# A change to a kernel

A Trainium2 kernel in Tile. Each change is traced through the code before it is run; then its result is given, and at the end why.

## The inputs

From the reference program:

~~~python
D_MODEL = 1024
BATCH = 1
SEQ = 1024
DEPTH = 2
DEC_BATCH = 8
DEC_SEQ = 8
PAST_LEN = 1024
PAGE_SIZE = 128
N_META = 16
N_EVEN = (DEPTH + 1) // 2
N_ODD = DEPTH // 2
D_SSM = D_MODEL // 2
SSM_GROUP = 16
N_SSM_GROUPS = D_SSM // SSM_GROUP
SSM_STATE = 64
HEAD_DIM = 64
N_Q_HEADS = (D_MODEL // 2) // HEAD_DIM
N_KV_HEADS = 2
GQ = N_Q_HEADS // N_KV_HEADS
D_Q = N_Q_HEADS * HEAD_DIM
D_KV = N_KV_HEADS * HEAD_DIM
D_IN_MIX = D_SSM + D_Q + 2 * D_KV
D_OUT_MIX = D_SSM + D_Q
WINDOW = 128
BLOCK = 128
N_BUCKETS = 32
MAX_DISTANCE = 128
CONV_DIM = D_MODEL
CONV_WIDTH = 31
D_FF = 2816
FFN_CONV_WIDTH = 3
EPS = 1e-6
NEG_INF = -1e30
kernel_name = 'hybrid_s5_swa_conformer_decode_step'
_first_inputs = setup_inputs
_narrow_inputs = setup_inputs
~~~

The reference program's inputs, by name, type and shape:

~~~text
x_prompt: float32 [1, 1024, 1024]
x_sample: float32 [8, 8, 1024]
state_ssm_re: float32 [1, 8, 32, 64]
state_ssm_im: float32 [1, 8, 32, 64]
cache_swa_k: float32 [1, 8, 128, 2, 64]
cache_swa_v: float32 [1, 8, 128, 2, 64]
state_conv: float32 [1, 8, 30, 1024]
state_ffn: float32 [2, 8, 2, 2816]
meta_tokens: float32 [16, 1024]
g_mix: float32 [2, 1024]
g_ffn: float32 [2, 1024]
g_final: float32 [1024]
w_in_mix: float32 [1, 1024, 1280]
ssm_lambda_re: float32 [1, 32, 64]
ssm_lambda_im: float32 [1, 32, 64]
ssm_log_step: float32 [1, 32]
ssm_b_re: float32 [1, 32, 64, 16]
ssm_b_im: float32 [1, 32, 64, 16]
ssm_c_re: float32 [1, 32, 16, 64]
ssm_c_im: float32 [1, 32, 16, 64]
ssm_d: float32 [1, 512]
ssm_w_glu: float32 [1, 512, 512]
ssm_b_glu: float32 [1, 512]
rel_bias: float32 [32, 8]
attn_sinks: float32 [1, 8]
w_out_mix: float32 [1, 1024, 1024]
conv_w_pw1: float32 [1, 1024, 2048]
conv_w_dw: float32 [1, 31, 1024]
conv_b_dw: float32 [1, 1024]
conv_ln_g: float32 [1, 1024]
conv_ln_b: float32 [1, 1024]
conv_w_pw2: float32 [1, 1024, 1024]
ffn_w_up: float32 [2, 1024, 5632]
ffn_w_conv: float32 [2, 3, 2816]
ffn_b_conv: float32 [2, 2816]
ffn_w_down: float32 [2, 2816, 1024]
~~~

## The kernel

This version passes the check below. Parts that the changes do not touch are left out, as marked.

~~~python
import math
from contextlib import ExitStack
import numpy as np
import concourse.bass as bass
import concourse.tile as tile
from concourse import mybir
from concourse._compat import with_exitstack
from concourse.masks import make_identity
F32 = mybir.dt.float32
F32R = mybir.dt.float32r
AF = mybir.ActivationFunctionType
OP = mybir.AluOpType
AX = mybir.AxisListType
PSUM = bass.MemoryType.PSUM
DRAM = bass.MemoryType.DRAM
P = 128
D = 1024
KT = D // P
DFF = 2816
NF = DFF // P
NMETA = 16
SEQ = 1024
DB = 8
DT = 8
HD = 64
WIN = 128
CW = 31
EPS = 1e-6
NEG = -1e30
INMIX = 1280
NK = 138
NKP = 130
# ... lines 33 to 38 stand in the diff
        self.n = n
        self.c = n // 2
        self.np = np_
        self.col0 = col0
        self.toks = [0, 128, 256, 384, n - 128]
class Weights:
    def __init__(self, nk, dma):
        self.nk = nk
        self.dma = dma
        n = -(-nk // 4)
        size = -(-nk // n)
        self.cuts = [(i * size, min(size, nk - i * size)) for i in range(n)]
        self.parts = {}
    def tiles(self, k):
        for i, (k0, n) in enumerate(self.cuts):
            if k0 <= k < k0 + n:
                hi, lo = self.parts[i]
                return hi[:, k - k0, :], lo[:, k - k0, :]
class Pair:
    def __init__(self, a, b):
        self.units = [a, b]
class Unit:
    def __init__(self, w, act, s, epi):
        self.w = w
        self.act = act
        self.s = s
        self.epi = epi
def dap(t, off, dims):
    return bass.AP(tensor=t.tensor, offset=t.offset + off, ap=dims)
class Trunk:
    def __init__(self, ctx, tc, a, o, stop=None, dbg=None):
        self.ctx, self.tc, self.nc = ctx, tc, tc.nc
        self.a, self.o = a, o
        self.A = Stream("A", 528, 528, 0)
        self.B = Stream("B", 576, 512, 528)
        self.bg = []
        self.dbg = dbg or {}
    def pools(self):
        tc, ctx = self.tc, self.ctx
        mk = lambda name, bufs=1, **k: ctx.enter_context(
            tc.tile_pool(name=name, bufs=bufs, reuse_waits="tile", **k))
        self.dram = ctx.enter_context(tc.tile_pool(name="dram", bufs=1, space=DRAM))
        self.psu = ctx.enter_context(tc.tile_pool(name="psu", bufs=3, space=PSUM))
        self.psb = ctx.enter_context(tc.tile_pool(name="psb", bufs=2, space=PSUM))
        self.const = mk("const")
        self.xa = mk("xa")
        self.xb = mk("xb")
        self.act = mk("act")
        self.wraw = mk("wraw", NRAW)
        self.wsp = mk("wsp", NSPL)
# ... lines 89 to 98 left out
        self.xbD = f("xbD", [P, KT * 576])
        self.xaD = f("xaD", [P, KT * 528])
        self.bD = f("bD", [8, P, 384])
    def right(self, name, bufs=1):
# ... lines 103 to 105 left out
    def small(self, shape, name="sm"):
        return self.tiny.tile(shape, F32, tag="s", name=name, padded_shape=[P, 16])
    def bank(self, name="bk"):
        return self.psb.tile([P, 512], F32, tag="b", name=name)
    def xtile(self, s, k):
        return (self.xA if s is self.A else self.xB)[:, k, :]
    def actpair(self, kind, k, n, rows=P):
        hi = self.act.tile([P, 576], F32R, tag=f"{kind}{k}h", name=f"{kind}{k}h")
        lo = self.act.tile([P, 576], F32R, tag=f"{kind}{k}l", name=f"{kind}{k}l")
        return hi[:, :n], lo[:, :n]
    def split(self, src, hi, lo, scale=None):
        nc = self.nc
        if scale is None:
            nc.scalar.copy(hi, src)
            nc.vector.tensor_tensor(lo, src, hi.bitcast(F32), op=OP.subtract)
        else:
            nc.scalar.activation(hi, src, AF.Copy, bias=0.0, scale=scale)
            nc.vector.scalar_tensor_tensor(lo, src, scale, hi.bitcast(F32), op0=OP.mult, op1=OP.subtract)
    def wblock(self, w2d, r0, nk, c0):
        def dma(raw, k0, n):
            r = r0 + k0 * P
            self.nc.sync.dma_start(raw[:, :n, :], w2d[r:r + n * P, c0:c0 + P].rearrange("(k p) m -> p k m", p=P))
        return Weights(nk, dma)
    def wblock_q(self, j):
        w = self.a["w_in_mix"][0]
        def dma(raw, k0, n):
            for h in range(2):
                c0 = 512 + h * 256 + j * HD
                self.nc.sync.dma_start(raw[:, :n, h * HD:(h + 1) * HD],
                                       w[k0 * P:(k0 + n) * P, c0:c0 + HD].rearrange("(k p) m -> p k m", p=P))
        return Weights(KT, dma)
    def wblock_oattn(self, m):
        w = self.a["w_out_mix"][0]
        def dma(raw, k0, n):
# ... lines 140 to 144 left out
    def plan(self, items):
# ... lines 146 to 148 left out
        for it in items:
            for u in (it.units if isinstance(it, Pair) else [it] if isinstance(it, Unit) else []):
                if u.w is not last:
                    last = u.w
                    u.w.p0 = len(self.pieces)
                    self.pieces += [(u.w, i) for i in range(len(u.w.cuts))]
    def load_to(self, n):
        while self.nl < min(n, len(self.pieces)):
            w, i = self.pieces[self.nl]
            raw = self.wraw.tile([P, 4, P], F32, tag="raw", name="raw")
            self.raws[self.nl] = raw
            w.dma(raw, *w.cuts[i])
            self.nl += 1
    def split_to(self, n):
        while True:
            self.load_to(self.ns + NRAW)
            if self.ns >= min(n, len(self.pieces)):
                break
            w, i = self.pieces[self.ns]
            k = w.cuts[i][1]
            hi = self.wsp.tile([P, 4, P], F32R, tag="whi", name="whi")
            lo = self.wsp.tile([P, 4, P], F32R, tag="wlo", name="wlo")
            w.parts[i] = (hi, lo)
            self.split(self.raws.pop(self.ns)[:, :k, :], hi[:, :k, :], lo[:, :k, :])
            self.ns += 1
    def run(self, items):
        for it in items:
            if not isinstance(it, (Unit, Pair)):
                it()
                continue
            units = it.units if isinstance(it, Pair) else [it]
            self.split_to(units[0].w.p0 + NSPL)
            for u, ps in zip(units, self.mm(units)):
                u.epi(ps)
    def mm(self, units):
        nc = self.nc
        acts, out = [], []
        for u in units:
            acts.append(u.act() if callable(u.act) else u.act)
            while len(acts[-1]) < u.w.nk:
                self.pump()
            out.append(self.psu.tile([P, 2, 512], F32, tag="u", name="pu"))
        nk = units[0].w.nk
        for k in range(nk):
            for u, act, ps in zip(units, acts, out):
                c = u.s.c
                hi, lo = act[k]
                whi, wlo = u.w.tiles(k)
                for pi, (wt, xt) in enumerate(((whi, hi), (whi, lo), (wlo, hi))):
# ... lines 198 to 209 stand in the diff
                    next(ent[0])
                except StopIteration:
                    self.bg.remove(ent)
                    break
    def add_bg(self, gen, rate=1.0):
        self.bg.append([gen, rate, 0.0])
    def drain_bg(self):
        while self.bg:
            self.pump()
    def rstd(self, ssq, out):
        nc = self.nc
        n = ssq.shape[-1]
        v = self.small([P, n], "v")
        nc.vector.tensor_scalar(v, ssq, 1.0 / D, EPS, op0=OP.mult, op1=OP.add)
        y = self.small([P, n], "y0")
        nc.gpsimd.tensor_tensor(y, v, self.mhalf[:, :n], op=OP.pow)
        t = self.small([P, n], "nt")
        nc.vector.tensor_tensor(t, y, y, op=OP.mult)
        nc.vector.tensor_tensor(t, t, v, op=OP.mult)
        nc.vector.tensor_scalar(t, t, -0.5, 1.5, op0=OP.mult, op1=OP.add)
        nc.vector.tensor_tensor(out, y, t, op=OP.mult)
    def tok_sums(self, s, acc):
        nc = self.nc
# ... lines 233 to 239 stand in the diff
        nc = self.nc
        ps = self.psu.tile([P, 2, 512], F32, tag="u", name="psum_r")
        flat = ps.rearrange("p a b -> p (a b)")
        for t, off in enumerate(s.toks):
            lo = 512 if t == 4 else off
            hi = min(off + P, s.n)
            nc.tensor.matmul(flat[:, lo:hi], r[:, t:t + 1].to_broadcast([P, P]),
                             self.ident[:, lo - off:hi - off], start=True, stop=True)
        if not keep:
            return flat[:, :s.n]
        R = self.tr.tile([P, 576], F32, tag=f"acc{s.name}", name="Rk", bufs=1)[:, :s.n]
        nc.scalar.copy(R, flat[:, :s.n])
        return R
    def make_h(self, s, R, gcol, kind, k0=0, k1=KT):
        nc = self.nc
        out = []
        for k in range(k0, k1):
            hf = self.t_tile(s.n, "hf")
            nc.vector.scalar_tensor_tensor(hf, self.xtile(s, k), self.pt[:, gcol + k:gcol + k + 1], R,
                                           op0=OP.mult, op1=OP.mult)
            hi, lo = self.actpair(kind, k, s.n)
            self.split(hf, hi, lo)
            out.append((hi, lo))
        return out
    def sq_acc(self, s, m, st):
        nc = self.nc
        if m == 0:
            st["acc"] = self.tr.tile([P, 576], F32, tag=f"acc{s.name}", name="acc", bufs=1)[:, :s.n]
            nc.scalar.activation(st["acc"], self.xtile(s, m), AF.Square)
            return
# ... lines 270 to 282 stand in the diff
            x = self.xtile(s, m)
            nc.vector.tensor_tensor(x.rearrange("p (a b) -> p a b", a=2), ps[:, :, :s.c],
                                    x.rearrange("p (a b) -> p a b", a=2), op=OP.add)
            if st is not None:
                self.sq_acc(s, m, st)
        return epi
    def constants(self):
        nc, c = self.nc, self.const
        self.ident = c.tile([P, P], F32, name="ident", tag="ident")
        self.ones = c.tile([P, P], F32, name="ones", tag="ones")
        self.onesm = c.tile([P, P], F32, name="onesm", tag="onesm")
        self.mhalf = c.tile([P, 16], F32, name="mhalf", tag="mhalf")
        self.pt = c.tile([P, 512], F32, name="pt", tag="pt")
        self.hbglu = c.tile([P, 4], F32, name="hbglu", tag="hbglu")
        self.hlng = c.tile([P, 8], F32, name="hlng", tag="hlng")
        self.hlnb = c.tile([P, 8], F32, name="hlnb", tag="hlnb")
        self.fhist = c.tile([P, NF, 2], F32, name="fhist", tag="fhist")
        self.fst = c.tile([P, 396], F32, name="fstt", tag="fstt")
        self.fin = c.tile([P, DB, 2, NF], F32, name="fin", tag="fin")
        make_identity(nc, self.ident)
        nc.gpsimd.memset(self.ones, 1.0)
        nc.gpsimd.memset(self.mhalf, -0.5)
    def load_x(self, s):
        nc, a = self.nc, self.a
        xp, xs, meta = a["x_prompt"][0], a["x_sample"].rearrange("b t d -> (b t) d"), a["meta_tokens"]
        kind = "a" if s is self.A else "y"
        self.xrow = []
        for t in range(5):
            for hf in range(2):
                i = 2 * t + hf
                v = self.act.tile([P, 576], F32, tag=f"{kind}{i // 2}{'hl'[i % 2]}", name="xrow")[:, :512]
                cs = slice(512 * hf, 512 * hf + 512)
                if s is self.A and t == 0:
                    nc.sync.dma_start(v[0:NMETA], meta[:, cs])
                    nc.sync.dma_start(v[NMETA:P], xp[0:P - NMETA, cs])
                elif s is self.B and t == 4:
                    nc.sync.dma_start(v[0:64], xp[960:1024, cs])
                    nc.sync.dma_start(v[64:128], xs[:, cs])
                else:
                    r0 = s.col0 + s.toks[t] - NMETA
                    nc.sync.dma_start(v, xp[r0:r0 + P, cs])
                self.xrow.append(v)
    def take_x(self, s):
        nc = self.nc
        x = self.area(s)[:, :, :s.n]
        if s is self.A:
            self.xA = x
        else:
            self.xB = x
        rows = self.xrow
        ssq = self.const.tile([P, 2, 5], F32, name="ssq" + s.name, tag="ssq" + s.name)
        for t, off in enumerate(s.toks):
            lo = 512 if t == 4 else off
            hi = min(off + P, s.n)
            for hf in range(2):
# ... lines 338 to 344 left out
                (nc.vector.tensor_copy if hf else nc.scalar.copy)(
                    x[:, 4 * hf:4 * hf + 4, lo:hi], f[:, :, lo - off:hi - off])
                yield
        sm = self.small([P, 5], "ssum")
        nc.vector.tensor_tensor(sm, ssq[:, 0], ssq[:, 1], op=OP.add)
        r = self.small([P, 5], "r0")
        self.rstd(sm, r)
        yield
        R = self.bcast(s, r, True)
# ... lines 354 to 356 left out
        for k in range(KT):
            out += self.make_h(s, R, self.pc["g_mix"], "a" if s is self.A else "y", k, k + 1)
            yield
    def load_params(self):
        nc, a = self.nc, self.a
        rows = [("g_mix", 16), ("g_ffn", 16), ("g_final", 8), ("ssm_b_glu", 4), ("ssm_d", 4),
                ("ffn_b_conv", 44), ("conv_b_dw", 8), ("conv_ln_g", 8), ("conv_ln_b", 8),
                ("ffn_w_conv", 132), ("conv_w_dw", 248)]
        self.pc = {}
        st = self.t_tile(512, "pst").rearrange("p (t f) -> p t f", t=4)
        r = 0
        for i, (name, n) in enumerate(rows):
            self.pc[name] = r
# ... lines 370 to 377 left out
    def take_params(self):
        nc = self.nc
        r, pc = self.npar, self.pc
# ... lines 381 to 385 left out
        for t, n, w in ((self.hbglu, "ssm_b_glu", 4), (self.hlng, "conv_ln_g", 8), (self.hlnb, "conv_ln_b", 8)):
            nc.gpsimd.tensor_scalar(t, self.pt[:, pc[n]:pc[n] + w], 0.5, None, op0=OP.mult)
    def area(self, s):
        if s is self.A:
            return self.xa.tile([P, KT, 552], F32, name="xA", tag="xA")
        return self.xb.tile([P, KT, 576], F32, name="xB", tag="xB")
    def spill(self, s):
        t, d = (self.xA, self.xaD) if s is self.A else (self.xB, self.xbD)
        self.nc.sync.dma_start(d.rearrange("p (k n) -> p k n", k=KT), t)
    def reload(self, s):
        t = self.area(s)[:, :, :s.n]
        d = self.xaD if s is self.A else self.xbD
        for h in range(2):
            self.nc.sync.dma_start(t[:, 4 * h:4 * h + 4], d.rearrange("p (k n) -> p k n", k=KT)[:, 4 * h:4 * h + 4])
        if s is self.A:
            self.xA = t
        else:
            self.xB = t
# ... lines 404 to 437 left out
    def prep_loads2(self):
        nc, a, pp = self.nc, self.a, self.prep
        for ri, bn in enumerate(("ssm_b_re", "ssm_b_im")):
# ... lines 441 to 443 left out
        for ri, cnm in enumerate(("ssm_c_re", "ssm_c_im")):
# ... lines 445 to 497 left out
    def s5_prep(self):
# ... lines 499 to 569 left out
        for _ in range(3):
# ... lines 571 to 591 left out
        for j in range(4):
# ... lines 593 to 617 left out
            dcol = self.pc["ssm_d"] + j
# ... lines 619 to 648 left out
            f1 = lambda ri: ta[:, ri, g4, :].unsqueeze(2).to_broadcast([P, 4, 9, 16])
            f2 = lambda ri: tb[:, ri, g4, :].unsqueeze(3).to_broadcast([P, 4, 9, 16])
            self.cmul(G, tt[:, 0], tt[:, 1], f1(0), f1(1), f2(0), f2(1), t1_, t2_)
# ... lines 652 to 654 left out
    def s5_main(self, gA):
# ... lines 656 to 659 left out
        SB = self.area(self.B)
# ... lines 661 to 700 left out
        def stage2(i):
            T, X, H = t_(i), x_(i), h_(i)
            g0 = 2 * i
            for ri in range(2):
                for gl in range(2):
                    V.tensor_tensor_scan(X[:, ri, gl], self.r8[:, g0 + gl:g0 + gl + 1].to_broadcast([P, NKP]),
# ... lines 707 to 710 left out
            hr, hi = H[:, 0, :, 1:NKP + 1], H[:, 1, :, 1:NKP + 1]
# ... lines 712 to 714 left out
            V.tensor_tensor(hi, co, X[:, 1], op=OP.mult)
            V.tensor_tensor(t1, si, X[:, 1], op=OP.mult)
            V.tensor_tensor(hi, hi, t2, op=OP.add)
            V.tensor_tensor(hr, hr, t1, op=OP.subtract)
            nc.scalar.copy(self.hf[:, :, g0:g0 + 2], H[:, :, :, NKP])
            for ri in range(2):
                nc.scalar.copy(H[:, ri, :, NKP:NK], self.h0[:, ri, :, g0:g0 + 2].rearrange("p b g -> p g b"))
# ... lines 722 to 776 left out
        for ri, (ps_, pp_) in enumerate((("ssm_re_s", "ssm_re_p"), ("ssm_im_s", "ssm_im_p"))):
            nc.sync.dma_start(dap(self.o[ps_], 0, [[P, P], [1, P]]), so[:, ri * P:(ri + 1) * P])
            nc.sync.dma_start(dap(self.o[pp_], 0, [[P, 16], [1, P]]), so[:16, 256 + ri * P:256 + (ri + 1) * P])
    def s5_gelu(self, s, j, kind, k0, out):
# ... lines 781 to 787 left out
        hi, lo = self.actpair(kind, k0 + j, s.n)
        self.split(gt, hi, lo)
        out.append((hi, lo))
# ... lines 791 to 835 left out
    def epi_v(self, s):
        def epi(ps):
            t = self.t_tile(s.n, "vst")
            self.nc.scalar.copy(t.rearrange("p (a b) -> p a b", a=2), ps[:, :, :s.c])
            self.add_bg(self.v_rows(s, t), 1)
# ... lines 841 to 861 left out
    def softmax_rows(self, pt, nq, nh, nk, sink, nsink):
        nc = self.nc
        V = nc.vector
        mx = self.small([P, 4], "mx")[:nq, :nh]
        V.tensor_reduce(mx, pt, axis=AX.X, op=OP.max)
        nm = self.small([P, 4], "nm")[:nq, :nh]
        V.scalar_tensor_tensor(nm, mx, -1.0, nsink[:nq], op0=OP.mult, op1=OP.min)
        es = self.small([P, 4], "es")[:nq, :nh]
        V.tensor_tensor(es, sink[:nq], nm, op=OP.add)
        sm = self.small([P, 4], "smx")[:nq, :nh]
# ... lines 872 to 881 left out
    def attn_blocks(self, tasks, at):
# ... lines 883 to 886 left out
        qs, live = {}, {}
# ... lines 888 to 896 left out
        for i in range(n + 3):
            if 0 <= i - 3:
                (c0, nq, kc0, nk, bcol, vsegs, oc), kv = todo[i - 3]
# ... lines 900 to 903 left out
                for k, (vt, ko, m) in enumerate(vsegs):
# ... lines 905 to 907 left out
            if 0 <= i - 2 < n:
                (c0, nq, kc0, nk, bcol, vsegs, oc), kv = todo[i - 2]
                d = live[i - 2]
                d["PT"] = []
                for k, (vt, ko, m) in enumerate(vsegs):
# ... lines 913 to 915 left out
                        nc.tensor.transpose(v[:, h, :], d["P"][:, h, ko:ko + m], self.ident[:nq, :nq])
                    t = ap.tile([P, 4, P], F32, name="PT", tag="PT", bufs=2)[:m, :, :nq]
                    nc.scalar.copy(t, v)
                    d["PT"].append(t)
                    yield
            if i < n:
                (c0, nq, kc0, nk, bcol, vsegs, oc), kv = todo[i]
                hs = slice(64 * kv, 64 * kv + 64)
                q = qs[i // 2]
                pt = ap.tile([P, 4, 256], F32, name="P", tag="P", bufs=2)[:nq, :, :nk]
                for pr in range(2):
                    ps = self.bank("sps")
                    v = ps.rearrange("p (h k) -> p h k", h=2)[:nq, :, :nk]
                    for hh in range(2):
                        nc.tensor.matmul(v[:, hh, :], q[hs, 2 * pr + hh, :], self.kT[hs, kc0:kc0 + nk],
                                         start=True, stop=True)
                    h0 = 4 * kv + 2 * pr
                    V.scalar_tensor_tensor(pt[:, 2 * pr:2 * pr + 2, :], v, HD ** -0.5,
                                           self.bias[:nq, h0:h0 + 2, bcol:bcol + nk], op0=OP.mult, op1=OP.add)
# ... lines 935 to 937 left out
                sm, es = self.softmax_rows(pt, nq, 4, nk, self.sink[:, sl], self.nsink[:, sl])
# ... lines 939 to 946 left out
    def attn_A(self, st):
        at = self.attn2.tile([P, 4, 576], F32, name="at", tag="at")
# ... lines 949 to 952 left out
        for b in range(1, 4):
            c0 = 16 + b * P
            tasks.append((c0, P, c0 - P, 256, 0, [(vA[:, b - 1], 0, P), (vA[:, b], P, P)], c0))
        yield from self.attn_blocks(tasks, at)
    def split_at(self, s, st, kind, k0):
        out = []
        for j in range(4):
            hi, lo = self.actpair(kind, k0 + j, s.n)
            self.split(st["at"][:, j, :s.n], hi, lo)
            out.append((hi, lo))
        st["atp"] = out
    def attn_B(self, st):
        nc, a = self.nc, self.a
        ap = self.attn2
        SB = self.area(self.B)
        at = self.attn2.tile([P, 4, 576], F32, name="at", tag="at")
# ... lines 969 to 972 left out
        for b in range(4):
            c0 = 528 + b * P
            tasks.append((c0, P, c0 - P, 256, 0, [(vA[:, 3] if b == 0 else vB[:, b - 1], 0, P), (vB[:, b], P, P)],
# ... lines 976 to 992 left out
        for grp in range(2):
# ... lines 994 to 997 left out
            kcs.append(kc)
            vcs.append(vc)
# ... lines 1000 to 1005 left out
        for grp in range(2):
# ... lines 1007 to 1021 left out
            kts.append(kt)
            vns.append(vn)
            yield
        pts, sums, trs = [], [], []
        for grp in range(2):
            kt = kts[grp]
            pt = ap.tile([P, 4, 256], F32, name="P", tag="P", bufs=2).rearrange("p a b -> p (a b)")[:, :272]
# ... lines 1029 to 1038 left out
            sums.append(self.softmax_rows(pt, P, 2, 136, self.sink_s, self.nsink_s))
            pts.append(pt)
# ... lines 1041 to 1044 left out
        for grp in range(2):
# ... lines 1046 to 1053 left out
            trs.append(t)
# ... lines 1055 to 1080 left out
    def epi_glu(self, s, m, g, kind, k0, out):
        def epi(ps):
# ... lines 1083 to 1087 left out
            hi, lo = g[m]
            nc.vector.tensor_tensor(t, hi.bitcast(F32), lo.bitcast(F32), op=OP.add)
            nc.vector.scalar_tensor_tensor(t, th, 1.0, t, op0=OP.add, op1=OP.mult)
            ohi, olo = self.actpair(kind, k0 + m, s.n)
            self.split(t, ohi, olo, scale=0.5)
            out.append((ohi, olo))
        return epi
    def ffn(self, layer, s, h, st):
        a = self.a
        wu, wd = a["ffn_w_up"][layer], a["ffn_w_down"][layer]
        ups, tail = [], []
        ys = {}
        g0 = 0
        gj = [0]
        for n in GROUPS:
            gj.append(gj[-1] + n)
        gate = {}
        for gi, n in enumerate(GROUPS):
            for j in range(gj[gi], gj[gi + 1]):
                ups.append(Unit(self.wblock(wu, 0, KT, j * P), h, s, self.epi_gate(layer, s, j, gate)))
                ups.append(Unit(self.wblock(wu, 0, KT, DFF + j * P), h, s, self.epi_up(layer, s, j, gate, ys)))
                if gi and j == gj[gi]:
                    ups += self.down(wd, s, gj[gi - 1], GROUPS[gi - 1], ys, None)
        tail = self.down(wd, s, gj[-2], GROUPS[-1], ys, st)
        return ups, tail
    def down(self, wd, s, j0, n, ys, st):
        return [Unit(self.wblock(wd, j0 * P, n, m * P), (lambda: [ys[j] for j in range(j0, j0 + n)]), s,
                     self.epi_res(s, m, st)) for m in range(KT)]
    def epi_gate(self, layer, s, j, gate):
        def epi(ps):
# ... lines 1118 to 1136 left out
            wc = lambda tap: self.pt[:, self.pc["ffn_w_conv"] + (layer * 3 + tap) * NF + j:][:, 0:1]
            bcol = self.pc["ffn_b_conv"] + layer * NF + j
# ... lines 1139 to 1145 left out
    def epi_up(self, layer, s, j, gate, ys):
        def epi(ps):
# ... lines 1148 to 1160 left out
            hi, lo = self.actpair("y", j % 8, s.n)
            self.split(y, hi, lo)
            ys[j] = (hi, lo)
# ... lines 1164 to 1166 left out
        st = self.t_tile(384, "fst")
# ... lines 1168 to 1176 left out
    def store_fstate(self, layer):
        nc = self.nc
        ps = self.bank("fps")
        fs = self.fst
        segs = ((0, 44), (44, 128), (172, 128), (300, 96))
        for i, (c0, n) in enumerate(segs):
            nc.tensor.transpose(ps[:n, i * P:(i + 1) * P], fs[:, c0:c0 + n], self.ident)
        so = self.t_tile(512, "fso")
        for i, (c0, n) in enumerate(segs):
            nc.scalar.copy(so[:n, i * P:(i + 1) * P], ps[:n, i * P:(i + 1) * P])
            o, off = (self.o["ffn_p"], layer * 44) if i == 0 else (self.o["ffn_s"], layer * 352 + c0 - 44)
            nc.sync.dma_start(dap(o, off * P, [[P, n], [1, P]]), so[:n, i * P:(i + 1) * P])
    def pw1(self, s, h, st):
        w = self.a["conv_w_pw1"][0]
        items = []
        hold = {}
        for j in range(KT):
# ... lines 1194 to 1197 left out
            def eg(ps, j=j):
# ... lines 1199 to 1205 left out
                nc.vector.scalar_tensor_tensor(gl[:, 30:30 + npp], th[:, :npp], 1.0, t[:, :npp],
                                               op0=OP.add, op1=OP.mult)
                if s is self.B:
                    sv = gl[:, 542:846].rearrange("p (b t) -> p b t", b=8)
                    nc.vector.scalar_tensor_tensor(sv[:, :, 30:38], th[:, 512:576].rearrange("p (b t) -> p b t", b=8),
                                                   1.0, t[:, 512:576].rearrange("p (b t) -> p b t", b=8),
                                                   op0=OP.add, op1=OP.mult)
                    nc.gpsimd.tensor_copy(self.cst[:, 0:240].rearrange("p (r j) -> p r j", r=30)[:, :, j],
                                          gl[:, 512:542])
                    nc.gpsimd.tensor_copy(
                        self.cst[:, 240:752].rearrange("p (b t j) -> p b t j", b=8, t=8)[:, :, :, j], sv[:, :, 30:38])
                else:
                    nc.gpsimd.tensor_copy(self.chist[:, j, :], gl[:, 528:558])
            items.append(Unit(self.wblock(w, 0, KT, j * P), h, s, ea))
            items.append(Unit(self.wblock(w, 0, KT, D + j * P), h, s, eg))
        return items
    def conv_prepare(self, s):
        nc, a = self.nc, self.a
        self.gl_ready = 0
        self.gl = self.cpool.tile([P, KT, 846], F32, name="gl", tag="gl")
        if s is self.A:
            nc.gpsimd.memset(self.gl[:, :, 0:30], 0.0)
            return
        nc.gpsimd.tensor_copy(self.gl[:, :, 0:30], self.chist)
        for b in range(DB):
            st = self.t_tile(256, "cst")
            nc.sync.dma_start(st[:120].rearrange("p (t f) -> p t f", t=2),
                              dap(a["state_conv"], b * 240 * P, [[P, 120], [120 * P, 2], [1, P]]))
            ps = self.bank("cps")
            for t in range(2):
                nc.tensor.transpose(ps[:, t * 120:(t + 1) * 120], st[:120, t * P:(t + 1) * P], self.ident[:120, :120])
            nc.scalar.copy(self.gl[:, :, 542 + 38 * b:542 + 38 * b + 30],
                           ps[:, :240].rearrange("p (r j) -> p j r", r=30))
        nc.sync.dma_start(dap(self.o["conv_s"], 0, [[30 * D, 8], [1, 22 * D]]),
                          dap(a["state_conv"], 8 * D, [[30 * D, 8], [1, 22 * D]]))
    def store_cstate(self):
        nc = self.nc
        cs = self.cst
        for c0, n, dst in ((0, 120, 0), (120, 120, 120)):
            ps = self.bank("cps")
            nc.tensor.transpose(ps[:n, :P], cs[:, c0:c0 + n], self.ident)
            so = self.t_tile(P, "cso")
            nc.scalar.copy(so[:n], ps[:n, :P])
            nc.sync.dma_start(dap(self.o["conv_p"], dst * P, [[P, n], [1, P]]), so[:n])
        for q in range(4):
            ps = self.bank("cps")
            nc.tensor.transpose(ps[:, :P], cs[:, 240 + q * P:240 + (q + 1) * P], self.ident)
            so = self.t_tile(P, "cso")
            nc.scalar.copy(so, ps[:, :P])
# ... lines 1255 to 1261 stand in the diff
        area = self.area(s)
        cv = [area[:, j, :s.n] for j in range(KT)]
        for j in range(KT):
            while self.gl_ready <= j:
                yield
            gl = self.gl[:, j]
            w = lambda i: self.pt[:, wd + i * KT + j:wd + i * KT + j + 1]
            b = self.pt[:, self.pc["conv_b_dw"] + j:][:, 0:1]
            npp = s.np
            acc = cv[j][:, :npp]
            nc.scalar.activation(acc, gl[:, 30:30 + npp], AF.Identity, bias=b, scale=w(30))
            if s is self.B:
                sv = gl[:, 542:846].rearrange("p (b t) -> p b t", b=8)
                sa = cv[j][:, 512:576].rearrange("p (b t) -> p b t", b=8)
                nc.scalar.activation(sa, sv[:, :, 30:38], AF.Identity, bias=b, scale=w(30))
            for i in range(30):
                V.scalar_tensor_tensor(acc, gl[:, i:i + npp], w(i), acc, op0=OP.mult, op1=OP.add)
                if s is self.B:
                    V.scalar_tensor_tensor(sa, sv[:, :, i:i + 8], w(i), sa, op0=OP.mult, op1=OP.add)
                if i % per == per - 1 or i == 29:
                    yield
        acc = self.cpool.tile([P, 576], F32, name="cacc", tag="cacc")[:, :s.n]
        V.tensor_tensor(acc, cv[0], cv[1], op=OP.add)
        for j in range(2, KT):
            V.tensor_tensor(acc, acc, cv[j], op=OP.add)
            if j % 2:
                yield
        yield
        mus = []
        for ch in range(2):
            ps = self.bank("mu")
            nc.tensor.matmul(ps[:, :s.c], self.onesm, acc[:, ch * s.c:(ch + 1) * s.c], start=True, stop=True)
            mus.append(ps[:, :s.c])
        for j in range(KT):
            for ch in range(2):
                sl = cv[j][:, ch * s.c:(ch + 1) * s.c]
                V.tensor_tensor(sl, sl, mus[ch], op=OP.subtract)
            if j == 0:
                acc = self.cpool.tile([P, 576], F32, name="cacc", tag="cacc")[:, :s.n]
                nc.scalar.activation(acc, cv[j], AF.Square)
            else:
                sq = self.t_tile(s.n, "csq")
                nc.scalar.activation(sq, cv[j], AF.Square)
                V.tensor_tensor(acc, acc, sq, op=OP.add)
            yield
        r = self.tok_sums(s, acc)
        yield
        R = self.bcast(s, r)
        rs = self.cpool.tile([P, 576], F32, name="cacc", tag="cacc")[:, :s.n]
        nc.scalar.copy(rs, R)
        yield
        for j in range(KT):
            z = cv[j]
            V.tensor_tensor(z, z, rs, op=OP.mult)
            nc.scalar.activation(z, z, AF.Identity, bias=self.hlnb[:, j:j + 1], scale=self.hlng[:, j:j + 1])
            th = self.t_tile(s.n, "zth")
            nc.scalar.activation(th, z, AF.Tanh)
            V.scalar_tensor_tensor(z, th, 1.0, z, op0=OP.add, op1=OP.mult)
# ... lines 1320 to 1332 stand in the diff
        r = self.tok_sums(s, st["acc"])
        for k in range(KT):
            x = self.xtile(s, k)
            nc.vector.tensor_scalar(x, x, self.pt[:, gc + k:gc + k + 1], None, op0=OP.mult)
            if not fast and k % 4 == 3:
                yield
        for t, off in enumerate(s.toks):
            ot = self.cpool.tile([P, D], F32, tag="ot", name="ot", bufs=2)
            for hf in range(2):
                ps = self.bank("ops")
                for kk in range(4):
                    nc.tensor.transpose(ps[:, kk * P:(kk + 1) * P], self.xtile(s, 4 * hf + kk)[:, off:off + P],
                                        self.ident)
                if hf:
                    nc.vector.tensor_scalar(ot[:, 512:1024], ps, r[:, t:t + 1], None, op0=OP.mult)
                else:
                    nc.scalar.mul(ot[:, 0:512], ps, r[:, t:t + 1])
            yp = self.o["y_prompt"][0]
            ysm = self.o["y_sample"].rearrange("b t d -> (b t) d")
            if s is self.A:
                r0, dst = {0: (16, yp[0:112]), 4: (112, yp[496:512])}.get(t, (0, yp[off - 16:off + 112]))
            else:
                r0, dst = (64, ysm) if t == 4 else (0, yp[512 + off:640 + off])
            nc.sync.dma_start(dst, ot[r0:r0 + dst.shape[0]])
            if not fast:
                yield
    def build(self):
        nc, a, tc = self.nc, self.a, self.tc
        A, B = self.A, self.B
        self.pools()
        self.ctx.enter_context(tc.manual_schedule())
        items = []
        add = items.append
        bg = lambda g, r: (lambda: self.add_bg(g(), r))
        self.h0A, self.h0B = [], []
        win = a["w_in_mix"][0]
        w2 = a["conv_w_pw2"][0]
        wg = a["ssm_w_glu"][0]
        wo = a["w_out_mix"][0]
        atA, atB = {}, {}
        def start():
            self.s5p = self.right("s5p")
            self.prep = self.right("prep")
            self.attn = tc.alloc_tile_pool(name="attn", bufs=1, reuse_waits="tile")
            self.kT = self.attn.tile([P, 1104], F32, name="kT", tag="kT")
            self.prep_loads()
            self.load_x(A)
            self.constants()
            self.load_params()
            self.load_to(NRAW)
            self.prep_loads2()
            self.s5_prep1()
            for _ in self.take_x(A):
                if len(self.h0A) == 0 and not hasattr(self, "ptdone"):
                    self.ptdone = True
                    self.take_params()
            self.load_x(B)
            self.add_bg(self.take_x(B), 1)
            self.add_bg(self.s5_prep(), 1)
        add(start)
        def in_units(s, h):
            us = [Unit(self.wblock(win, 0, KT, j * P), h, s, self.epi_u(s, j)) for j in range(4)]
            ks = [Unit(self.wblock(win, 0, KT, 1024), h, s, self.epi_k(s)),
                  Unit(self.wblock(win, 0, KT, 1152), h, s, self.epi_v(s))]
            return us, ks + [Unit(self.wblock_q(j), h, s, self.epi_q(s, j)) for j in range(4)]
        uA, kA = in_units(A, lambda: self.h0A)
        uB, kB = in_units(B, lambda: self.h0B)
        items += [Pair(uA[0], uA[1])] + uA[2:] + kA
        def close_prep():
            self.drain_bg()
            self.prep.release()
            self.attn2 = tc.alloc_tile_pool(name="attn2", bufs=1, reuse_waits="tile")
            self.add_bg(self.attn_setup(), 1)
        add(close_prep)
        gA, gB, yaA, yaB = [], [], [], []
        items += uB[:1]
        add(bg(lambda: self.s5_main(gA), 1))
        items += uB[1:2]
        add(bg(lambda: self.attn_A(atA), 1))
        items += uB[2:] + kB
        def gelu_b():
            for j in range(4):
                self.s5_gelu(B, j, "y", 4, gB)
                yield
        add(bg(gelu_b, 1))
        nstA, nstB = {}, {}
        for m in range(4):
            add(Unit(self.wblock(wg, 0, 4, m * P), gA, A, self.epi_glu(A, m, gA, "y", 0, yaA)))
        def free_s5():
            self.drain_bg()
            self.s5p.release()
            self.reload(A)
            self.reload(B)
        add(free_s5)
        for m in range(KT):
            add(Unit(self.wblock(wo, 0, 4, m * P), yaA, A, self.epi_res(A, m)))
        for m in range(4):
            add(Unit(self.wblock(wg, 0, 4, m * P), gB, B, self.epi_glu(B, m, gB, "y", 0, yaB)))
# ... lines 1431 to 1439 stand in the diff
        add(start_attn_b)
        pA, pB = {}, {}
        ups, tail = self.ffn(0, A, (lambda: nstA["h"]), pA)
        items += ups
        add(self.drain_bg)
        items += tail[:2]
        def after_attn():
            self.split_at(B, atB, "a", 0)
            self.reload(B)
            self.attn2.release()
            self.attn.release()
            self.cpool = self.right("cpool")
            self.cst = self.cpool.tile([P, 752], F32, name="cstt", tag="cstt")
            self.chist = self.cpool.tile([P, KT, 30], F32, name="chist", tag="chist")
            nc.gpsimd.memset(self.onesm, 1.0 / D)
            self.load_fstate(0)
# ... lines 1456 to 1493 stand in the diff
        ups, tail = self.ffn(1, B, (lambda: rB["h"]), zB)
        items += ups
        add(self.drain_bg)
        items += tail[:2] + [lambda: self.store_fstate(1)] + tail[2:]
        self.plan(items)
        self.run(items)
        for _ in self.final_out(B, zB, fast=True):
            pass
        self.cpool.release()
@with_exitstack
def tile_hybrid_trunk(ctx: ExitStack, tc: tile.TileContext, a: dict, o: dict):
    Trunk(ctx, tc, a, o).build()
_INS = ["x_prompt", "x_sample", "state_ssm_re", "state_ssm_im", "cache_swa_k", "cache_swa_v", "state_conv",
        "state_ffn", "meta_tokens", "g_mix", "g_ffn", "g_final", "w_in_mix", "ssm_lambda_re", "ssm_lambda_im",
        "ssm_log_step", "ssm_b_re", "ssm_b_im", "ssm_c_re", "ssm_c_im", "ssm_d", "ssm_w_glu", "ssm_b_glu",
        "rel_bias", "attn_sinks", "w_out_mix", "conv_w_pw1", "conv_w_dw", "conv_b_dw", "conv_ln_g", "conv_ln_b",
        "conv_w_pw2", "ffn_w_up", "ffn_w_conv", "ffn_b_conv", "ffn_w_down"]
_OUTS = [("y_prompt", (1, 1024, 1024)), ("y_sample", (8, 8, 1024)), ("ssm_re_p", (1, 1, 32, 64)),
         ("ssm_im_p", (1, 1, 32, 64)), ("swa_k_p", (1, 1, 128, 2, 64)), ("swa_v_p", (1, 1, 128, 2, 64)),
         ("conv_p", (1, 1, 30, 1024)), ("ffn_p", (2, 1, 2, 2816)), ("ssm_re_s", (1, 8, 32, 64)),
         ("ssm_im_s", (1, 8, 32, 64)), ("swa_k_s", (1, 8, 128, 2, 64)), ("swa_v_s", (1, 8, 128, 2, 64)),
         ("conv_s", (1, 8, 30, 1024)), ("ffn_s", (2, 8, 2, 2816))]
def shape_constants():
    n = 384
    dist = 255 - np.arange(n)
    big = np.maximum(dist, 16).astype(np.float32)
    large = 16 + (np.log(big / np.float32(16)) / np.float32(math.log(8.0)) * np.float32(16)).astype(np.int32)
    bucket = np.where(dist < 16, dist, np.minimum(large, 31))
    bucket = np.where((dist >= 0) & (dist < WIN), bucket, 32)
    onehot = (bucket[None, :] == np.arange(33)[:, None]).astype(np.float32)
    mask16 = (np.arange(P)[:, None] % 16 == np.arange(16)[None, :]).astype(np.float32)
    return {"c_onehot": onehot, "c_mask16": mask16}
def kernel(**inputs):
    import concourse.bacc as _bacc
    from concourse.bass_utils import run_bass_kernel_spmd as _run
    nc = _bacc.Bacc("TRN2", target_bir_lowering=False, num_devices=1)
    arrays, a, o = {}, {}, {}
    src = {n: np.ascontiguousarray(inputs[n]) for n in _INS}
    src.update(shape_constants())
    for name, v in src.items():
        arrays[f"in_{name}"] = v
        a[name] = nc.dram_tensor(f"in_{name}", v.shape, mybir.dt.from_np(v.dtype), kind="ExternalInput").ap()
    for name, shape in _OUTS:
        o[name] = nc.dram_tensor(f"out_{name}", shape, F32, kind="ExternalOutput").ap()
    with tile.TileContext(nc) as tc:
        tile_hybrid_trunk(tc, a, o)
    r = _run(nc, [arrays], core_ids=[0])
    return tuple(r.results[0][f"out_{name}"] for name, _ in _OUTS)
~~~

## The check

Each version is built for the chip and then run in the instruction-level simulator with its race detector on. The run must end, and the outputs must be finite and agree with the reference within bounds. A version can fail by a data race, a semaphore race, a deadlock, NaN or inf, wrong values, a read of memory that it has not written, or a refusal by the build. The simulator fills memory that was never written with NaN and refuses most reads of bytes that still belong to an earlier tile. Tile gives a tile its slot at its first write; tiles of one tag take their slots in the order in which the code first writes them, while other ready work may be reordered; a deadlock over slots is found when the kernel is built. The race detector takes semaphore waits and drains, with what follows from them, as order. Queue order serves between TensorE's matmuls and transposes, except in the row-tile case below; on another engine it does not order a compute instruction's write after an earlier compute instruction's read, whatever the distance. It also counts as data races, when nothing orders them, two engines on one PSUM bank and 32-partition quadrant, reads included; two matmuls from different row tiles of one tiling mode into one bank and quadrant; and two Pool instructions in which different Q7 cores both read or both write the same 16 partitions, the cores being counted from each operand's start partition. A wait on an engine's compute instruction covers its earlier compute instructions. Most reads of SBUF or PSUM bytes last written under another tensor's name are refused, padding included.

## Change 1, to the kernel above

~~~diff
--- before.py
+++ after.py
@@ -33,6 +33,8 @@
 GROUPS = (6, 6, 5, 5)
 NRAW = 4
 NSPL = 5
+RA = 1.0
+RB = 1.0
 class Stream:
     def __init__(self, name, n, np_, col0):
         self.name = name
@@ -198,12 +200,15 @@
                     for ch in range(2):
                         nc.tensor.matmul(ps[:, ch, :c], wt, xt[:, ch * c:(ch + 1) * c],
                                          start=(k == 0 and pi == 0), stop=(k == nk - 1 and pi == 2))
-            if k % 2 or k == nk - 1:
-                self.pump()
+            for u in units:
+                for i, (k0, n) in enumerate(u.w.cuts):
+                    if k == k0 + n - 1:
+                        self.split_to(u.w.p0 + i + 1 + NSPL)
+            self.pump()
         return out
     def pump(self):
         for ent in list(self.bg):
-            ent[2] += ent[1]
+            ent[2] += 0.5 * ent[1]
             while ent[2] >= 1:
                 ent[2] -= 1
                 try:
@@ -233,7 +238,7 @@
         ps = self.psu.tile([P, 2, 512], F32, tag="u", name="psum_s")
         for t, off in enumerate(s.toks):
             nc.tensor.matmul(ps[:, 0, t:t + 1], acc[:, off:off + P], self.ones[:, 0:1], start=True, stop=True)
-        r = self.small([P, 5], "r")
+        r = self.const.tile([P, 5], F32, name="r" + s.name, tag="r" + s.name)
         self.rstd(ps[:, 0, 0:5], r)
         return r
     def bcast(self, s, r, keep=False):
@@ -270,13 +275,20 @@
         sq = self.t_tile(s.n, "sq")
         nc.scalar.activation(sq, self.xtile(s, m), AF.Square)
         nc.vector.tensor_tensor(st["acc"], st["acc"], sq, op=OP.add)
-    def norm_items(self, s, gcol, kind, st):
-        def f1():
-            st["r"] = self.tok_sums(s, st["acc"])
-        def f2():
-            R = self.bcast(s, st["r"])
-            st["h"] = self.make_h(s, R, gcol(), kind)
-        return f1, f2
+    def norm(self, s, gcol, kind, st, wait=4):
+        for _ in range(wait):
+            yield
+        r = self.tok_sums(s, st["acc"])
+        for _ in range(5):
+            yield
+        R = self.bcast(s, r, True)
+        yield
+        for k in range(KT):
+            st["h"] += self.make_h(s, R, gcol, kind, k, k + 1)
+            yield
+    def start_norm(self, s, gname, g0, kind, st):
+        st["h"] = []
+        self.add_bg(self.norm(s, self.pc[gname] + g0, kind, st), 2)
     def epi_res(self, s, m, st=None):
         def epi(ps):
             nc = self.nc
@@ -1255,7 +1267,7 @@
             for b in range(2):
                 nc.sync.dma_start(dap(self.o["conv_s"], ((2 * q + b) * 30 + 22) * D, [[P, 64], [1, P]]),
                                   so[64 * b:64 * b + 64])
-    def conv_bg(self, s, st, per=2):
+    def conv_bg(self, s, st, per=1):
         nc = self.nc
         V = nc.vector
         wd = self.pc["conv_w_dw"]
@@ -1320,13 +1332,16 @@
             yield
         st["z"] = cv
     def split_z(self, s, st, kind):
-        out = []
         for j in range(KT):
             hi, lo = self.actpair(kind, j, s.n)
             self.split(st["z"][j], hi, lo)
-            out.append((hi, lo))
-        st["zp"] = out
-        self.reload(s)
+            if j == KT - 1:
+                self.reload(s)
+            st["zp"].append((hi, lo))
+            yield
+    def start_z(self, s, st, kind):
+        st["zp"] = []
+        self.add_bg(self.split_z(s, st, kind), 1)
     def final_out(self, s, st, fast=False):
         nc = self.nc
         gc = self.pc["g_final"]
@@ -1431,9 +1446,9 @@
         add(lambda: self.split_at(A, atA, "a", 4))
         for m in range(KT):
             add(Unit(self.wblock_oattn(m), (lambda: atA["atp"]), A, self.epi_res(A, m, nstA)))
-        n1, n2 = self.norm_items(A, lambda: self.pc["g_ffn"], "a", nstA)
         yaBu = [Unit(self.wblock(wo, 0, 4, m * P), yaB, B, self.epi_res(B, m)) for m in range(KT)]
-        items += yaBu[:1] + [n1] + yaBu[1:3] + [n2] + yaBu[3:]
+        add(lambda: self.start_norm(A, "g_ffn", 0, "a", nstA))
+        items += yaBu
         def start_attn_b():
             self.spill(B)
             self.add_bg(self.attn_B(atB), 0.7)
@@ -1456,38 +1471,38 @@
         add(after_attn)
         items += tail[2:]
         obs = [Unit(self.wblock_oattn(m), (lambda: atB["atp"]), B, self.epi_res(B, m, pB)) for m in range(KT)]
-        n1, n2 = self.norm_items(A, lambda: self.pc["g_mix"] + KT, "y", pA)
-        items += [n1] + obs[:2] + [n2] + obs[2:]
+        add(lambda: self.start_norm(A, "g_mix", KT, "y", pA))
+        items += obs
         cA, cB = {}, {}
         def start_conv(s, st, rate):
             self.spill(s)
             self.add_bg(self.conv_bg(s, st), rate)
         add(lambda: self.conv_prepare(A))
         pw = self.pw1(A, (lambda: pA["h"]), cA)
-        n1, n2 = self.norm_items(B, lambda: self.pc["g_ffn"], "a", pB)
-        items += [n1] + pw[:1] + [n2] + pw[1:2] + [lambda: start_conv(A, cA, 0.6)] + pw[2:]
+        add(lambda: self.start_norm(B, "g_ffn", 0, "a", pB))
+        items += pw[:2] + [lambda: start_conv(A, cA, RA)] + pw[2:]
         qA, qB = {}, {}
         ups, tail = self.ffn(0, B, (lambda: pB["h"]), qB)
         items += ups
         add(self.drain_bg)
-        items += tail[:2] + [lambda: self.split_z(A, cA, "a"), lambda: self.store_fstate(0)] + tail[2:]
+        items += [lambda: self.start_z(A, cA, "a")] + tail[:2] + [lambda: self.store_fstate(0)] + tail[2:]
         p2 = [Unit(self.wblock(w2, 0, KT, m * P), (lambda: cA["zp"]), A, self.epi_res(A, m, qA)) for m in range(KT)]
-        n1, n2 = self.norm_items(B, lambda: self.pc["g_mix"] + KT, "y", qB)
-        items += [n1] + p2[:1] + [n2] + p2[1:]
+        add(lambda: self.start_norm(B, "g_mix", KT, "y", qB))
+        items += p2
         add(lambda: self.conv_prepare(B))
         pw = self.pw1(B, (lambda: qB["h"]), cB)
-        n1, n2 = self.norm_items(A, lambda: self.pc["g_ffn"] + KT, "a", qA)
-        items += [n1] + pw[:1] + [n2] + pw[1:2] + [lambda: start_conv(B, cB, 0.75)] + pw[2:]
+        add(lambda: self.start_norm(A, "g_ffn", KT, "a", qA))
+        items += pw[:2] + [lambda: start_conv(B, cB, RB)] + pw[2:]
         add(self.store_cstate)
         rA, rB = {}, {}
         ups, tail = self.ffn(1, A, (lambda: qA["h"]), rA)
         items += ups
         add(self.drain_bg)
-        items += tail[:2] + [lambda: self.split_z(B, cB, "a")] + tail[2:4]
+        items += [lambda: self.start_z(B, cB, "a")] + tail[:4]
         items += [Unit(self.wblock(w2, 0, KT, m * P), (lambda: cB["zp"]), B, self.epi_res(B, m, rB))
                   for m in range(KT)]
-        n1, n2 = self.norm_items(B, lambda: self.pc["g_ffn"] + KT, "a", rB)
-        items += [n1] + tail[4:5] + [n2] + tail[5:]
+        add(lambda: self.start_norm(B, "g_ffn", KT, "a", rB))
+        items += tail[4:]
         add(lambda: self.load_fstate(1))
         add(lambda: self.add_bg(self.final_out(A, rA), 0.25))
         zB = {}
~~~

### Trace

1. The diff in order.
- `RA`, `RB`: plain numbers, both 1.0.
- `mm`: `split_to` now runs inside the k loop for every unit at each piece end, touching tags `raw`, `whi`, `wlo`. `pump` runs at every k.
- `pump`: each call adds half the rate.
- `tok_sums`: `r` moves from the small ring to const tags `rA`/`rB`.
- `norm`, `start_norm`: the norm becomes a background generator touching PSUM tag `u`, tag `acc{s.name}` and the a/y activation tags.
- `conv_bg`: `per` goes from 2 to 1.
- `split_z`, `start_z`: the z split becomes a generator that reloads x at j=7.
- `build`: these starts replace the foreground items.

2. Weight pieces, ordinary unit. With `nk=8`, `n=2` and `size=4`, so the cuts are (0,4),(4,4). Take p0=4. `run` calls `split_to(9)`, so pieces through 8 exist. At k=3, `split_to(4+0+1+5)` adds piece 9. Pieces 4..8 held the five slots, and piece 4 had its last matmul at k=3. At k=7 piece 10 follows the last use of piece 5. The middle case nk=5 has cuts (0,3),(3,2), with ends at k=2 and k=4, and each end retires one piece. The last pieces are bounded by `min(n, len(self.pieces))`. Raw ring: `load_to(self.ns + NRAW)` adds raw ns+3 after raw ns-1 was split, so four slots suffice.

3. Weight pieces, the pair. The first compute item is `Pair(uA[0], uA[1])`. `plan` gives unit 0 p0=0 (pieces 0,1) and unit 1 p0=2 (pieces 2,3). `run` splits 0..4, which fills all five slots. During k=0..3 the matmuls read pieces 0 and 2. At k=3 the new loop visits both units:
- unit 0: `split_to(0+0+1+5)=split_to(6)` creates piece 5;
- unit 1: `split_to(2+0+1+5)=split_to(8)` creates pieces 6 and 7.
That is three new pieces, while only 0 and 2 are finished. Pieces 1 and 3 are read at k=4..7, and piece 4 belongs to `uA[2]`. The live set with piece 7 would be 1,3,4,5,6,7: six tiles on five slots of `whi`, and the same on `wlo`. If the ring goes strictly by age, piece 6 already asks for piece 1's slot.

4. Can that wait resolve? The first write of piece 7 is `nc.scalar.copy(hi, src)`, written before the k=4..7 matmuls that must release its slot. If ScalarE is kept in written order, everything later on it stands behind that copy. VectorE stands behind the matching `lo` subtraction, which reads that `hi`. TensorE could still go on, if the builder lets it pass the unallocated write and if nothing on TensorE before the k=7 matmuls needs ScalarE or VectorE work written after the block.

5. What stands on TensorE in that interval? The pumps at k=3 and k=5 advance `take_x(B)` and `s5_prep`, both at rate 1. `take_x(B)` takes one step at each of k=1,3,5 and evacuates with `(nc.vector.tensor_copy if hf else nc.scalar.copy)`. Assuming one bank per step, the k=1 bank is drained before the block and the k=3 bank waits on the blocked VectorE. The k=5 bank can take the k=1 slot, so `take_x` alone fits in the two `psb` slots. One further bank use or dependent transpose from `s5_prep` at k=3 or k=5 would stop TensorE before k=7 and close the cycle. Those early `s5_prep` lines are left out. The kernel also enters `tc.manual_schedule()`; if that keeps the written order on each engine, nothing later on ScalarE or VectorE can pass the blocked split, and the release then depends on whether TensorE can go on to k=7. The over-request is certain, and the cycle is likely but not proved.

6. `h` lists: does `mm` see growth? `st["h"] += ...` extends the same list that `u.act()` returned, and `while len(acts[-1]) < u.w.nk: self.pump()` waits for eight entries. `zp` uses append on one list. The generators are in `bg` by then, so the loops end.

7. Norm storage. `bcast(s, r, True)` writes `Rk` under tag `accA`/`accB`, bufs 1, after `tok_sums` read the old acc. The next `sq_acc` m=0 on that stream comes after all `make_h` calls: norm takes about 19 resumes at one per pump, `yaBu` and `obs` give 32 pumps each, and the consumers wait for full lists. `r` in const survives the five yields. Its next same-tag user, the stream's next norm, `conv_bg` or `final_out`, starts after that stream's norm is done. In PSUM tag `u`, one unit holds `pu`, `psum_s` and `psum_r`: three slots.

8. Activation tags. Norm A "a" runs beside `yaBu`, which reads y. Norm A "y" runs beside `obs`, which reads a0..3. Norm B "a" runs beside `pw`, which reads y. `split_z` "a" follows every `ups` unit that read a. The last norm B "a" starts after the B `p2` units that read `zp`. Each overwrite follows its readers.

9. x areas. `spill(A)` follows `pw[:2]`, which cannot begin before norm A finished reading xA. In `split_z` all eight reads of z are written before `self.reload(s)` at j=7, and the last append follows the reload. So `epi_res` of `p2` sees the reloaded tile.

10. `conv_bg` with `per=1` changes only yields: `i % 1 == 0` is always true, so i=0, 15 and 29 each yield once. `gl_ready` still guards each j, and `drain_bg` precedes `start_z`. Operand engines and shapes stay those of existing helpers.

11. Weighing. The norm, z and conv moves close. The pair's `split_to(8)` asks for six live split pieces on five slots while the readers of pieces 1 and 3 are still to be written. It is met at the first compute item. The forecast is a slot deadlock found at the build. The doubt is whether TensorE can run ahead to k=7, since the left-out `s5_prep` lines and the manual schedule's rule decide that.

Verdict before the run: it deadlocks (chance of passing: 42 in 100).

### Result

The version deadlocked.

~~~text
DeadlockException: Deadlock detected!
Tile psc_610 (needed by I-611, InstMatmult from kernel.py::551) is waiting for a slot of tag 'b' of pool 'psb' (bufs=2); all of that tag's slots are held by psc_603, xps_583.
Tile whi_575 (needed by I-577, InstTensorCopy from kernel.py::121) is waiting for a slot of tag 'whi' (without tag= or offset=, a tile's tag is its name) of pool 'wsp' (bufs=5); all of that tag's slots are held by whi_438, whi_450, whi_456, whi_563, whi_569.
Tile raw_579 (needed by I-580, InstDMACopy from kernel.py::129) is waiting for a slot of tag 'raw' (without tag= or offset=, a tile's tag is its name) of pool 'wraw' (bufs=4); all of that tag's slots are held by raw_454, raw_460, raw_567, raw_573.
If the tiles on a line above must be live at the same time, raise bufs= for their tag or give some of them another tag.
  line 1553, in kernel: with tile.TileContext(nc) as tc:
~~~

## Trying a fix

Step 3 found the fault: `whi_575` is piece 7, refused while all five slots of `wsp` are held. The `raw_579` and `psc_610` waits are likely queued behind it. The repair tried here counts retired pieces over all units of the pair, not from each unit's `p0`.

~~~diff
--- before.py
+++ after.py
@@ -201,8 +201,6 @@
                         nc.tensor.matmul(ps[:, ch, :c], wt, xt[:, ch * c:(ch + 1) * c],
                                          start=(k == 0 and pi == 0), stop=(k == nk - 1 and pi == 2))
-            for u in units:
-                for i, (k0, n) in enumerate(u.w.cuts):
-                    if k == k0 + n - 1:
-                        self.split_to(u.w.p0 + i + 1 + NSPL)
+            done = sum(k0 + n <= k + 1 for u in units for k0, n in u.w.cuts)
+            self.split_to(units[0].w.p0 + done + NSPL)
             self.pump()
         return out
~~~

At k=3 of the pair `done` is 2, so the target is 7: pieces 5 and 6 take the slots of 0 and 2, beside live 1, 3 and 4. At k=7 the target is 9. Single units keep their former targets. The pair is the only item with two units. The remaining risk is a second fault in the background norms or the left-out generators that the build stop hid; no such conflict shows in the printed lines. Chance of passing: 82 in 100.

The patched version passed the check.

The run confirms the count: with retired pieces summed over the pair, the three reported waits are gone, and the check found no second fault. The `psc_610` wait was more than queued behind `whi_575`: its matmul held up TensorE before the matmuls that free the pieces. The patch cures the fault and keeps the prefetch inside the k loop. It gives up only the early split of piece 7, which moves from k=3 to k=7. No other printed place needs mending, since `build` makes one `Pair`. The patched version was not run on a chip.

## Why change 1 failed

The rule comes from the code and the message: a slot can be had again only once its tile's last reader is done, so with a full ring, a prefetch that adds more pieces than have retired must wait for matmuls that are written after it. It deadlocks when those matmuls in turn stand behind work that needs the blocked engines. Here three pieces were asked for when two had retired, and TensorE stood at `psc_610`, whose tag's slots were held by tiles not yet released. Before the change, `split_to` was called only in `run`, between items, when every matmul of the previous item was already written.

On a chip. The build stops while the instructions are being ordered, so no program exists and nothing reaches a chip.

The trace in hindsight. Step 3 decided it, and its count held in the run of the patched version. Step 5 left open whether TensorE could reach k=7; the message shows it waiting for a `psb` slot, so a further bank user beside `take_x`, likely `s5_prep`, closed the cycle. Step 3's condition "strictly by age" was not needed: a piece got a slot while older pieces were still held. Step 5's view of `s5_prep` rested on left-out lines and was marked so. The closing of the norm, z and conv moves in steps 6 to 10 agrees with the pass.

To carry over. When a prefetch moves inside a loop that serves a pair of units, count at each call the pieces added against those whose last read is already written, and then check whether background work on the same engines must pass the blocked split before the freeing matmuls.
